# A change to a kernel

A Trainium2 kernel in raw Bass. Each change is traced through the code before it is run; then its result is given, and at the end why.

## The inputs

From the reference program:

~~~python
D_MODEL = 1024
BATCH = 1
SEQ = 128
DEPTH = 2
DEC_BATCH = 1
DEC_SEQ = 512
PAST_LEN = 128
GRID_W = 64
N_EVEN = (DEPTH + 1) // 2
N_ODD = DEPTH // 2
EPS = 1e-6
NEG_INF = -1e30
ROPE_BASE = 10000.0
ATTN_Q_BLOCK = 128
A_HEADS = 4
A_DK = 64
A_DV = 128
A_GATE_RANK = 16
A_GATE_TAU = 16.0
A_CHUNK = 64
B_HEADS = 8
B_Q_RANK = 256
B_KV_RANK = 256
B_NOPE = 64
B_ROPE = 64
B_V = 64
C_GROUPS = 4
C_GROUP_W = 128
C_WINDOWS = (2, 4, 8, 16)
D_HEADS = 8
D_KV_HEADS = 2
D_HEAD = 64
D_WINDOW = 128
D_BLOCK = 128
P_HEADS = 8
P_NKEYS = 128
P_EXPERTS = P_NKEYS * P_NKEYS
P_QDIM = 256
P_TOPK = 16
P_TOKEN_BLOCK = 128
EVEN_SPLIT = (A_HEADS * A_DK, A_HEADS * A_DK, A_HEADS * A_DV, A_HEADS * A_DV, A_GATE_RANK, A_GATE_RANK, B_Q_RANK, B_KV_RANK, B_ROPE)
EVEN_IN = sum(EVEN_SPLIT)
EVEN_MIX = A_HEADS * A_DV + B_HEADS * B_V
ODD_SPLIT = (C_GROUPS * C_GROUP_W, D_HEADS * D_HEAD, D_KV_HEADS * D_HEAD, D_KV_HEADS * D_HEAD)
ODD_IN = sum(ODD_SPLIT)
~~~

The reference program's inputs, by name, type and shape:

~~~text
x_prompt: float32 [1, 128, 1024]
x_sample: float32 [1, 512, 1024]
state_gla: float32 [1, 1, 2, 4, 64, 128]
cache_mla_ckv: float32 [1, 1, 128, 256]
cache_mla_krope: float32 [1, 1, 128, 64]
cache_win_kv: float32 [1, 1, 2, 128, 2, 64]
c: float32 [1, 1024]
c_ctx: float32 [1024]
g_norm: float32 [2, 2, 1024]
w_ada: float32 [2, 1024, 6144]
b_ada: float32 [2, 6144]
w_in_even: float32 [1, 1024, 2144]
w_gate_up: float32 [1, 2, 16, 256]
b_gate_up: float32 [1, 2, 256]
g_gla_out: float32 [1, 128]
g_mla_cq: float32 [1, 256]
g_mla_ckv: float32 [1, 256]
w_mla_uq: float32 [1, 256, 1024]
w_mla_uk: float32 [1, 256, 512]
w_mla_uv: float32 [1, 256, 512]
g_mla_qn: float32 [1, 128]
g_mla_kn: float32 [1, 128]
w_out_even: float32 [1, 1024, 1024]
w_in_odd: float32 [1, 1024, 1280]
w_pool: float32 [1, 4, 128, 128]
pool_scale: float32 [1, 512]
g_win_qn: float32 [1, 64]
g_win_kn: float32 [1, 64]
win_sink: float32 [1, 8]
w_out_odd: float32 [1, 1024, 1024]
peer_wq: float32 [2, 1024, 2048]
peer_subkeys: float32 [2, 8, 2, 128, 128]
peer_u: float32 [2, 16384, 1024]
peer_v: float32 [2, 16384, 1024]
~~~

## The kernel

This version passes the check below. Parts that the changes do not touch are left out, as marked.

~~~python
from contextlib import ExitStack
import numpy as np
import concourse.bass as bass
from concourse import mybir
F32 = mybir.dt.float32
U32 = mybir.dt.uint32
F32R = mybir.dt.float32r
ACT = mybir.ActivationFunctionType
ALU = mybir.AluOpType
AX = mybir.AxisListType
P = 128
D = 1024
KD = D // P
NT = 5
T = NT * P
EPS = 1e-6
LAYERS = 2
NH = 8
TOPK = 16
NEXP = 128
GROUP = 2
NG = NEXP // GROUP
# ... lines 23 to 30 left out
LOWEST = -3.0e38
# ... lines 32 to 35 left out
XC0, QD0, KD0, VD0, ODD_W = 0, 512, 1024, 1152, 1280
ODD_CHUNKS = [(0, 512), (512, 512), (1024, 256)]
C_ID, C_IOTA, C_CUM, C_REST, C_IND, C_SEL, C_ROPE, C_MASK = 0, 128, 256, 512, 768, 770, 1026, 1538
C_ONE = 2050
C_N = 2052
# ... lines 41 to 43 left out
def build_program(nc, a):
    ctx = ExitStack()
    with ctx:
        def sb(name, shape, dt=F32):
            return ctx.enter_context(nc.sbuf_tensor(name, shape, dt))
# ... lines 49 to 57 left out
        const = sb("const", [P, C_N])
# ... lines 59 to 61 left out
        gate = at_known_place("gate", [P, 2, 2, D])
        ring = at_known_place("ring", [P, 4, 4096])
        arena = at_known_place("arena", [P, 16384])
        silu_c = sb("silu_c", [P, KD, 2])
        ada_col = sb("ada_col", [P, 2, 2, KD, 2])
        mod = sb("mod", [P, 2, KD, 2])
        stat = sb("stat", [P, 64])
# ... lines 69 to 75 stand in the diff
        iota = const[:, C_IOTA:C_IOTA + P]
        cum = [const[:, C_CUM + P * i:C_CUM + P * (i + 1)] for i in range(2)]
# ... lines 78 to 81 left out
        def views(base, *sizes):
            out, at = [], base
            for n in sizes:
                out.append(arena[:, at:at + n])
                at += n
# ... lines 87 to 92 stand in the diff
            NT * EVEN_W, 512, 512, 512, 512, 512, 1024, 128, 512, 512)
# ... lines 94 to 102 left out
        probs = spare[:, 6144:7424].rearrange("p (b n) -> p b n", b=2)
# ... lines 104 to 108 left out
        vals, qk, qT, att_o = views(NT * EVEN_W, 6 * 512, 1024, 1024, 512)
        vals = vals.rearrange("p (t n) -> p t n", t=6)
        sq10 = arena[:, 0:1024]
        pT = arena[:, EVEN_W:EVEN_W + 1280].rearrange("p (b n) -> p b n", b=2)
        po_ = arena[:, 0:NT * ODD_W].rearrange("p (t n) -> p t n", t=NT)
        (yT, kT2, k2, qn, qT2, soft_s, probs2, pT2, kctx, vctx, sqo, att_o2) = views(
            NT * ODD_W, 1280, 1536, 256, 512, 512, 1024, 1024, 1024, 128, 128, 512, 512)
        yT = yT.rearrange("p (b n) -> p b n", b=2)
        kT2 = kT2.rearrange("p (v n) -> p v n", v=2)
# ... lines 118 to 125 stand in the diff
        subk = subk.rearrange("p (g n) -> p g n", g=16)
# ... lines 127 to 132 stand in the diff
        cols = cols.rearrange("p (b k t) -> p b k t", b=2, k=3)
        acc, _, _, gmat = views(0, NT * D, KD * T, 2 * GROUP * T, RGROUP * T)
# ... lines 135 to 144 left out
        u_lo, u_hi = ([rounded(f"u_{part}{b}", [P, GROUP * D], "ring", 2 * b * 4096 + at) for b in range(2)]
                      for part, at in (("lo", 0), ("hi", GROUP * D)))
# ... lines 147 to 154 stand in the diff
        gate_in gate_exp pick_ready cols_ready hot_ready gated_a gated_p g_full g_free stage_out0 stage_out1
# ... lines 156 to 159 left out
        sem = {n: ctx.enter_context(nc.semaphore(n)) for n in names}
        total = {}
# ... lines 162 to 167 left out
            def due(self, name, step=1):
                return sem[name], self.next(name) * step
            def after(self, name, k):
                if k > 0:
                    self.eng.wait_ge(sem[name], k)
            def give(self, ins, name):
                ins.then_inc(sem[name], 1)
                total[name] = total.get(name, 0) + 1
                self.eng.wait_ge(sem[name], total[name])
            def link(self, ins):
                self.give(ins, self.chain)
        def bc(ap, n, at):
            ap = ap.unsqueeze(at)
            shape = [int(s) for s in ap.shape]
            shape[at] = n
            return ap.broadcast_to(shape)
        freed = {}
        marks = {}
# ... lines 186 to 197 stand in the diff
        block = ctx.enter_context(nc.Block())
        @block.tensor
        def _(pe):
            me = Turn(pe)
            mm = nc.tensor.matmul
            tr = nc.tensor.transpose
# ... lines 204 to 213 left out
            def copied():
                pe.wait_ge(sem["d_free"], me.n["d_full"])
                pe.wait_ge(sem["a_free"], me.n["a_full"])
            last_stream = ["d_full"]
            def open_d():
                n = me.next("d_full") - 1
                me.after("d_free", n - 1)
                last_stream[0] = "d_full"
                return bank[n % 2]
            def open_a():
                n = me.next("a_full") - 1
                me.after("a_free", n - 1)
                last_stream[0] = "a_full"
                return bank[2 + n % 2]
            def open_s():
# ... lines 229 to 252 stand in the diff
                               start=True, stop=True).then_inc(sem["a_full"], 1)
                    else:
                        out = open_d()
                        for k in range(4):
                            last = tr(out[:, 2 * k:2 * k + 2], row[:, P * k:P * (k + 1)], ident[0:2, 0:2])
                        last.then_inc(sem["d_full"], 1)
# ... lines 259 to 265 left out
                    last.then_inc(sem["a_full"], 1)
# ... lines 267 to 269 left out
                    last.then_inc(sem["d_full"], 1)
# ... lines 271 to 280 left out
                        last.then_inc(sem["d_full" if to_d else "a_full"], 1)
                    slot_done()
                mark(("proj", layer[0]))
            def gla():
                copied()
                pe.wait_ge(sem["wgu_in"], 16)
                for t in range(NT):
                    pt = pe_[:, t, :]
                    tr(open_d()[0:32, 0:P], pt[:, GL0:GL0 + 32], ident).then_inc(sem["d_full"], 1)
                    pe.wait_ge(sem["d_free"], me.n["d_full"])
                    mm(open_d()[:, :], glT[0:33, :], wgu[0:33, :], start=True, stop=True).then_inc(sem["d_full"], 1)
# ... lines 292 to 297 left out
                        last.then_inc(sem["a_full"], 1)
# ... lines 299 to 303 left out
                    last.then_inc(sem["a_full"], 1)
# ... lines 305 to 331 left out
                    pe.wait_ge(sem["s_free"], me.n["s_full"] - 1)
# ... lines 333 to 337 left out
                    last.then_inc(sem["d_full"], 1)
# ... lines 339 to 352 left out
                for t in range(NT):
# ... lines 354 to 357 left out
                    last.then_inc(sem["a_full"], 1)
                mark("oa")
            def attend(q_lhs, keys):
                out = open_s().rearrange("p a b -> p (a b)")
# ... lines 362 to 381 stand in the diff
                w_uk = w[:, 2048:3072].rearrange("p (k n) -> p k n", k=2)
                w_uv = w[:, 3072:4096].rearrange("p (k n) -> p k n", k=2)
                for kt in range(6):
                    pe.wait_ge(*me.due("ckv_ready"))
# ... lines 386 to 389 left out
                    last.then_inc(sem["d_full"], 1)
                    pe.wait_ge(sem["d_free"], me.n["d_full"])
# ... lines 392 to 402 left out
                        last.then_inc(sem["a_full"], 1)
                copied()
                for qt in range(NT):
# ... lines 406 to 409 left out
                    last.then_inc(sem["d_full"], 1)
                    pe.wait_ge(sem["d_free"], me.n["d_full"])
# ... lines 412 to 416 left out
                        last.then_inc(sem["d_full"], 1)
# ... lines 418 to 425 left out
                        last.then_inc(sem["a_full"], 1)
                    copied()
                    tiles = [0] if qt == 0 else [1, 2, 3, 4, 5]
                    mark(("scores", qt))
                    def scores(h):
                        q_lhs = qT[:, P * h:P * (h + 1)]
                        if qt == 0:
# ... lines 433 to 444 stand in the diff
                out = open_a()
                src = att_o if layer[0] == 0 else att_o2
                for i in range(4):
                    last = tr(out[:, P * i:P * (i + 1)], src[:, P * i:P * (i + 1)], ident)
                last.then_inc(sem["a_full"], 1)
            def odd():
# ... lines 451 to 459 left out
                    mm(out[:, 0:P], xc[0], band[:, g, 0, :], start=True, stop=True).then_inc(sem["d_full"], 1)
# ... lines 461 to 465 left out
                    last.then_inc(sem["d_full"], 1)
                    pe.wait_ge(sem["d_free"], me.n["d_full"])
                    for at, n in ((0, 512), (512, P)):
                        mm(open_a()[:, 0:n], w_pool[:, g, :], yT[:, g % 2, at:at + n],
                           start=True, stop=True).then_inc(sem["a_full"], 1)
# ... lines 471 to 476 left out
                    last.then_inc(sem["a_full"], 1)
                    mark(("odd_k", kt))
                pe.wait_ge(sem["kvctx_in"], 32)
                for qt in range(NT):
# ... lines 481 to 484 left out
                    last.then_inc(sem["a_full"], 1)
                    copied()
                    tiles = window_tiles(qt)
                    def scores(h):
                        part = slice(64 * (h % 2), 64 * (h % 2) + 64)
                        q_lhs = qT2[part, P * (h // 2):P * (h // 2 + 1)]
                        local = [t for t in tiles if t < NT]
                        keys = [(kT2[part, h // 4, P * local[0]:P * (local[-1] + 1)], 0, P * len(local))]
# ... lines 493 to 505 stand in the diff
                for n in range(2):
# ... lines 507 to 511 left out
                        last.then_inc(sem["d_full"], 1)
                    slot_done()
            def route(l):
                copied()
                pe.wait_ge(sem["subk_in"], 16 * (l + 1))
                for g in range(16):
                    if g % 4 == 0:
                        w = slot().rearrange("p (k n) -> p k n", k=KD)
                    for at, n in ((0, 512), (512, P)):
                        out = open_a()
                        for k in range(KD):
                            last = mm(out[:, 0:n], w[:, k, P * (g % 4):P * (g % 4 + 1)], hT[:, k, at:at + n],
                                      start=(k == 0), stop=(k == KD - 1))
                        last.then_inc(sem["a_full"], 1)
                    if g % 4 == 3:
                        slot_done()
                    pe.wait_ge(sem["a_free"], me.n["a_full"])
                    out = open_s()
                    for t in range(NT):
# ... lines 531 to 538 stand in the diff
                    last.then_inc(sem["d_full"], 1)
# ... lines 540 to 563 left out
                def values(b, n):
                    pe.wait_ge(sem["v_split"], n)
                    pe.wait_ge(sem["act_ready"], n * GROUP)
                    for m in range(2 * NT):
                        t, half = m // 2, m % 2
                        pe.wait_ge(sem["o_free"], (n - 1) * (2 * NT) + (m + 1))
                        for j in range(GROUP):
                            for i, (w, v) in enumerate(((act_hi, v_hi), (act_hi, v_lo), (act_lo, v_hi))):
                                last = mm(bank[(2 * b + m) % 4][:, :], R(w[b][:, j, P * t:P * (t + 1)]),
                                          R(v[b][:, D * j + 512 * half:D * j + 512 * half + 512]),
                                          start=(j == 0 and i == 0), stop=(j == GROUP - 1 and i == 2))
                        last.then_inc(sem["o_full"], 1)
# ... lines 576 to 587 left out
            pe.sem_inc(sem["g_full"], 4)
            pe.sem_inc(sem["o_full"], 1)
# ... lines 590 to 596 stand in the diff
                    gla()
# ... lines 598 to 607 left out
        def _(act):
# ... lines 609 to 611 left out
            def take_a():
                n = me.next("a_full")
                act.wait_ge(sem["a_full"], n)
                return bank[2 + (n - 1) % 2]
            def copy_a(dst, w=512, func=ACT.Copy, **how):
                out = take_a()
                src = out[0:int(dst.shape[0]), 0:w]
# ... lines 619 to 628 stand in the diff
                            copy_a(gate[:, kind // 3, c, 512 * n:512 * n + 512])
            def norm(l, s):
                if l == 0 and s == 0:
                    act.wait_ge(sem["x_in"], 16)
# ... lines 633 to 670 left out
            def mla():
# ... lines 672 to 679 left out
                for qt in range(NT):
# ... lines 681 to 685 left out
                    def soften(h):
                        act.wait_ge(*me.due("m_ready"))
                        at = 2 * ((marks[("scores", qt)]["s_full"] + h) % 2)
                        out = pair[:, at:at + 2, :].rearrange("p a b -> p (a b)")
# ... lines 690 to 700 stand in the diff
                    scale = vecs[:, S_PS + g:S_PS + g + 1]
# ... lines 702 to 707 left out
                for qt in range(NT):
# ... lines 709 to 711 left out
                    def soften(h):
                        act.wait_ge(*me.due("m_ready"))
                        bias = stat[:, 32 + h:33 + h]
                        give(do(probs2[:, h % 2, 0:n], soft_s[:, h % 2, 0:n], ACT.Exp, bias=bias,
                                accum_out=sums[:, h:h + 1]), "p_ready")
                        give(do(sinks[:, h:h + 1], vecs[:, S_SINK + h:S_SINK + h + 1], ACT.Exp, bias=bias), "es_ready")
# ... lines 718 to 727 stand in the diff
# ... lines 728 to 780 left out
            act.sem_inc(sem["g_free"], G_AHEAD)
            act.sem_inc(sem["gelu_done"], 4)
# ... lines 783 to 789 stand in the diff
                    gla()
                    mla()
                else:
# ... lines 793 to 799 stand in the diff
        @block.sync
        def _(sp):
            sp.sem_inc(sem["stage_out0"], 16)
            sp.sem_inc(sem["stage_out1"], 16)
            def after(name, k):
                if k > 0:
                    sp.wait_ge(sem[name], k)
            def load(n):
# ... lines 808 to 810 left out
                src = items[n]
                w = int(src.shape[1])
                sp.dma_start(ring[:, n % 2, 0:w], src).then_inc(sem[f"slot_in{n % 2}"], 16)
            for l in range(LAYERS):
                first = 0 if l == 0 else per_layer[0]
# ... lines 816 to 830 stand in the diff
                sp.dma_start(v_raw[0], a["peer_v"][l, 0]).then_inc(sem["v_in0"], 16)
                jobs = TB // 4
                with sp.Fori(0, NB // 2) as i:
                    for b in range(2):
                        sp.wait_ge(sem["g_free"], i * (2 * jobs) + (G_AHEAD + l * NB * jobs + jobs * (b + 1)))
# ... lines 836 to 866 left out
            sp.wait_ge(sem["x_done"], 4)
# ... lines 868 to 871 left out
        def _(pool):
            def routing_matrix(l):
                jobs = TB // 4
                with pool.Fori(0, NB // 2) as i:
                    for b in range(2):
                        for n in range(jobs):
                            m = b * jobs + n
                            pool.wait_ge(sem["hot_ready"], i * (2 * jobs) + (l * NB * jobs + m + 1))
# ... lines 880 to 885 stand in the diff
            pool.dma_start(wgu[0:33, :], a["w_gu"]).then_inc(sem["wgu_in"], 16)
            for r in range(2):
                pool.dma_start(s_in[64 * r:64 * r + 64, :, :].rearrange("k d (q v) -> k d q v", q=2),
                               a["state_in"][:, :, r]).then_inc(sem["s_in_in"], 16)
# ... lines 890 to 896 left out
            pool.dma_start(ctx_ckv, a["ctx_ckv"]).then_inc(sem["ctx_in"], 16)
            pool.dma_start(ctx_kr, a["ctx_kr"]).then_inc(sem["ctx_in"], 16)
            pool.wait_ge(sem["ckv_ready"], 1)
            pool.dma_start(a["ckv"], pe_[:, 0, CKV0:CKV0 + 256]).then_inc(sem["out_cache"], 16)
# ... lines 901 to 906 stand in the diff
                    pool.dma_start(a["win"][0], po_[:, 0, KD0:KD0 + P]).then_inc(sem["out_cache"], 16)
# ... lines 908 to 913 stand in the diff
        @block.vector
        def _(dve):
            me = Turn(dve, "chain_v")
            V = nc.vector
            tt, ts, stt = V.tensor_tensor, V.tensor_scalar, V.scalar_tensor_tensor
            link, give = me.link, me.give
            def take_d():
                n = me.next("d_full")
                dve.wait_ge(sem["d_full"], n)
                return bank[(n - 1) % 2]
# ... lines 924 to 927 left out
            def signal(name):
                dve.sem_inc(sem[name], 1)
                total[name] = total.get(name, 0) + 1
            def rstd(ss, n):
# ... lines 932 to 942 stand in the diff
                        out = take_d()
# ... lines 944 to 949 stand in the diff
                         "mods_done")
            def norm(l, s):
                dve.wait_ge(*me.due("ss_ready"))
# ... lines 953 to 970 left out
                            give(V.tensor_copy(dst[:, t, at:at + w], out[:, 0:w]), "d_free")
# ... lines 972 to 978 left out
                    give(V.tensor_copy(glT[0:32, :], out[0:32, 0:P]), "d_free")
# ... lines 980 to 993 left out
                    give(V.tensor_copy(qdT[:, t, :, :], out[:, :].rearrange("p (q n) -> p q n", q=4)), "d_free")
# ... lines 995 to 1006 left out
                    give(V.tensor_copy(pt[:, 0:512], out[:, :]), "d_free")
                me.after("a_free", marks["gla_tiles"]["a_full"])
# ... lines 1009 to 1013 left out
                        dve.wait_ge(sem["s_in_in"], 32)
# ... lines 1015 to 1062 left out
                give(V.tensor_copy(ckvT, out[:, 0:256]), "d_free")
            def mla():
# ... lines 1065 to 1073 left out
                        dve.wait_ge(sem["ctx_in"], 32)
# ... lines 1075 to 1084 left out
                    give(V.tensor_copy(qk3[:, :, 0:64], out[:, :].rearrange("p (h n) -> p h n", h=NH)), "d_free")
# ... lines 1086 to 1094 left out
                for qt in range(NT):
# ... lines 1096 to 1099 left out
                        give(V.tensor_copy(qk[:, 512 * g:512 * g + 512], out[:, :]), "d_free")
# ... lines 1101 to 1113 left out
                    def biggest(h):
# ... lines 1115 to 1135 stand in the diff
                link(V.tensor_reduce(stat[:, at:at + heads], s3, AX.X, ALU.add))
# ... lines 1137 to 1141 left out
            def odd():
                for g in range(4):
                    out = take_d()
                    give(V.tensor_copy(yT[:, g % 2, 0:P], out[:, 0:P]), "d_free")
                    out = take_d()
                    give(V.tensor_copy(yT[:, g % 2, P:T], out[:, :]), "d_free")
# ... lines 1148 to 1153 left out
                        dve.wait_ge(sem["kvctx_in"], 32)
# ... lines 1155 to 1160 left out
                for qt in range(NT):
# ... lines 1162 to 1173 left out
                    def biggest(h):
                        out = take_s().rearrange("p a b -> p (a b)")
                        s_ = soft_s[:, h % 2, :]
                        for i, (at, w, m_at) in enumerate(parts):
                            ins = stt(s_[:, at:at + w], out[:, at:at + w], WIN_SCALE, wmask[:, m_at:m_at + w],
                                      ALU.mult, ALU.add)
                            if i + 1 < len(parts):
                                link(ins)
                        give(ins, "s_free")
# ... lines 1183 to 1197 stand in the diff
                        g = gate[:, 0, int(t > 0), 512 * n:512 * n + 512]
# ... lines 1199 to 1201 left out
                        ins = tt(xs, xs, tmp, ALU.add)
# ... lines 1203 to 1255 stand in the diff
                                       out[:, 0:3 * P].rearrange("p (k n) -> p k n", k=3)), "d_free")
# ... lines 1257 to 1290 left out
                        dve.wait_ge(sem["o_free"], (n - 1) * (2 * NT) + (m + 4))
                        dve.wait_ge(sem["o_full"], (n - 1) * (2 * NT) + (m + 2))
                        part = acc[:, t, 512 * half:512 * half + 512]
                        tt(part, part, bank[(2 * b + m) % 4][:, :], ALU.add).then_inc(sem["o_free"], 1)
# ... lines 1295 to 1325 left out
                dve.wait_ge(sem["o_free"], 4 + (l + 1) * 2 * NT * NG)
# ... lines 1327 to 1332 left out
            layer = [0]
            dve.wait_ge(sem["const_in"], 32)
            dve.wait_ge(sem["x_in"], 16)
# ... lines 1336 to 1342 stand in the diff
                    gla()
# ... lines 1344 to 1368 left out
    pos = np.arange(512)
# ... lines 1370 to 1415 left out
    ins = {
        "const": constants(),
        "vecs": vecs,
        "x": cat([v["x_prompt"][0], v["x_sample"][0]], 0),
        "w_gu": w_gu,
        "state_in": v["state_gla"][0, 0].reshape(2, 2, 2, 64, P).transpose(3, 0, 2, 1, 4),
# ... lines 1422 to 1437 left out
    for n, (at, w) in enumerate(EVEN_CHUNKS):
        ins[f"w_in0_{n}"] = slabs(w_even[:, at:at + w])
    for n, (at, w) in enumerate(ODD_CHUNKS):
        ins[f"w_in1_{n}"] = slabs(v["w_in_odd"][0][:, at:at + w])
    ins = {k: np.ascontiguousarray(x) for k, x in ins.items()}
# ... lines 1443 to 1452 left out
~~~

## The check

Each version is built for the chip and then run in the instruction-level simulator with its race detector on. The run must end, and the outputs must be finite and agree with the reference within bounds. A version can fail by a data race, a semaphore race, a deadlock, NaN or inf, wrong values, a read of memory that it has not written, or a refusal by the build. The simulator fills memory that was never written with NaN and refuses most reads of bytes that still belong to an earlier tile.

## Change 1, to the kernel above

~~~diff
--- before.py
+++ after.py
@@ -69,7 +69,7 @@
         sums = sb("sums", [P, NH])
         sinks = sb("sinks", [P, NH])
         sums40 = sb("sums40", [P, NT * NH])[:, :]
-        tmp_i = sb("tmp_i", [P, TOPK], U32)
+        tmp_i = sb("tmp_i", [P, NT, TOPK], U32)
         bank = [ctx.enter_context(nc.psum_tensor(f"bank{i}", [P, 512], F32)) for i in range(4)]
         pair = ctx.enter_context(nc.psum_tensor("pair", [P, 4, 512], F32))
         ident = const[:, C_ID:C_ID + P]
@@ -87,6 +87,7 @@
             assert at <= 16384
             return out
         bias_rows, ada_rows = views(12288, 1024, 1024)
+        bias_next, rows_next = (gate[:, 0, c, :] for c in range(2))
         xn0, xn1, junk = views(8192, 1024, 1024, 1024)
         pe_ = arena[:, 0:NT * EVEN_W].rearrange("p (t n) -> p t n", t=NT)
         (la, eb, en, es, kiT, attT, glT, sq5, wgu) = views(
@@ -118,8 +119,8 @@
         soft_s = soft_s.rearrange("p (b n) -> p b n", b=2)
         probs2 = probs2.rearrange("p (b n) -> p b n", b=2)
         pT2 = pT2.rearrange("p (b n) -> p b n", b=2)
-        (pickT, top_v, top_i, subk, qsT, sc_cut, cand, cand_cut, fin_v, fin_p, hot, pick, posab) = views(
-            0, 3 * T, 1280, 1280, 2048, 1280, P, 256, 256, 640, 640, 2048, 1920, 1280)
+        (pickT, top_v, top_i, subk, qsT, cand, cand_cut, fin_v, fin_p, hot, pick, place, place_u) = views(
+            0, 3 * T, 1280, 1280, 2048, 1280, 1280, 1280, 640, 640, NT * 256, 1920, 80, 80)
         pickT = pickT.rearrange("p (k t) -> p k t", k=3)
         top_v5 = top_v.rearrange("p (t h c k) -> p t h c k", t=NT, h=NH, c=2)
         top_i5 = top_i.rearrange("p (t h c k) -> p t h c k", t=NT, h=NH, c=2)
@@ -127,6 +128,10 @@
         qsT = qsT.rearrange("p (b t) -> p b t", b=2)
         fin_v4 = fin_v.rearrange("p (t h k) -> p t h k", t=NT, h=NH)
         pick3 = pick.rearrange("p (w t n) -> p w t n", w=3, t=NT)
+        hot = hot.rearrange("p (t k n) -> p t k n", t=NT, k=TOPK)
+        cand, cand_cut = (c.rearrange("p (t n) -> p t n", t=NT) for c in (cand, cand_cut))
+        place = place.rearrange("p (t k) -> p t k", t=NT)
+        place_u = place_u.bitcast(U32).rearrange("p (t k) -> p t k", t=NT)
         (stage, hots, cols) = views(1920, 8192, 4096, 192)
         stage = stage.rearrange("p (b j t) -> p b j t", b=2, j=P)
         hots = hots.rearrange("p (b c q n) -> p b c q n", b=4, c=2, q=4)
@@ -147,8 +152,8 @@
         v_lo, v_hi = ([rounded(f"v_{part}{b}", [P, GROUP * D], "ring", (2 * b + 1) * 4096 + at) for b in range(2)]
                       for part, at in (("lo", 0), ("hi", GROUP * D)))
         names = """
-        const_in x_in bias_in0 bias_in1 slot_in0 slot_in1 wgu_in s_in_in ctx_in kvctx_in subk_in
-        silu_done mods_done ss_ready var_ready std_ready xn_ready
+        const_in x_in bias_in0 bias_in1 bias_in2 bias_in3 slot_in0 slot_in1 slot_in2 slot_in3 wgu_in s_in_in ctx_in kvctx_in subk_in
+        silu_done row_ready row_out0 row_out1 cols_in gates_in mods_done ss_ready var_ready std_ready xn_ready
         z_part z_exp la_ready exps_mul ctx_state s_ready oa_ready
         ckv_ready k_ready q_ready m_ready p_ready es_ready x_done
         d_full d_free a_full a_free s_full s_free
@@ -186,12 +191,15 @@
         items = []
         per_layer = []
         for l in range(LAYERS):
-            items += [a["w_ada"][l, n] for n in range(12)]
+            if l == 0:
+                items += [a["w_ada"][l, n] for n in range(12)]
             items += [a[f"w_in{l}_{n}"] for n in range(5 if l == 0 else 3)]
             items += [a["w_mla"] if l == 0 else a["w_band"]]
             items += [a[f"w_out{l}"][n] for n in range(2)]
             items += [a["peer_wq"][l, n] for n in range(4)]
             per_layer.append(len(items))
+        freed_next = []
+        mod_rows = nc.dram_tensor("mod_rows", (2, 6 * D), F32, kind="Internal").ap()
         routing = nc.dram_tensor("routing", (NR, P, NB, RGROUP, TB), F32, kind="Internal").ap()
         def window_tiles(qt):
             return [0] if qt == 0 else [t for t in (qt - 1, qt, qt + 1) if 1 <= t < NT] + [5]
@@ -229,24 +237,29 @@
                 n = me.next("s_full") - 1
                 me.after("s_free", n - 1)
                 return pair[:, 2 * (n % 2):2 * (n % 2) + 2, :]
-            def ada(l):
-                if l == 0:
-                    pe.wait_ge(*me.due("silu_done"))
-                    pe.wait_ge(sem["const_in"], 32)
-                else:
-                    pe.wait_ge(sem["o_free"], 4 + 2 * NT * NG * l)
+            def modulation(out, w, bias, arrived):
+                for k in range(KD):
+                    mm(out[0:2, :], silu_c[:, k, :], w[:, k, :], start=(k == 0), stop=False)
+                pe.wait_ge(*arrived)
+                return mm(out[0:2, :], const[0:1, C_ONE:C_ONE + 2], bias, start=False, stop=True)
+            def next_modulation(n):
+                pe.wait_ge(sem[f"slot_in{2 + n % 2}"], 16 * (n // 2 + 1))
+                modulation(open_a(), ring[:, 2 + n % 2, :].rearrange("p (k n) -> p k n", k=KD),
+                           bias_next[0:1, 512 * (n % 2):512 * (n % 2) + 512],
+                           (sem[f"bias_in{2 + n % 2}"], 16 * (n // 2 + 1))).then_inc(sem["a_full"], 1)
+                freed_next.append(me.n["a_full"])
+            def ada():
+                pe.wait_ge(*me.due("silu_done"))
+                pe.wait_ge(sem["const_in"], 32)
                 for n in range(12):
                     w = slot().rearrange("p (k n) -> p k n", k=KD)
                     out = open_d()
-                    for k in range(KD):
-                        mm(out[0:2, :], silu_c[:, k, :], w[:, k, :], start=(k == 0), stop=False)
-                    i = l * 12 + n
-                    pe.wait_ge(sem[f"bias_in{i % 2}"], 16 * (i // 2 + 1))
-                    mm(out[0:2, :], const[0:1, C_ONE:C_ONE + 2], bias_rows[0:1, 512 * (i % 2):512 * (i % 2) + 512],
-                       start=False, stop=True).then_inc(sem["d_full"], 1)
+                    half = slice(512 * (n % 2), 512 * (n % 2) + 512)
+                    modulation(out, w, bias_rows[0:1, half],
+                               (sem[f"bias_in{n % 2}"], 16 * (n // 2 + 1))).then_inc(sem["d_full"], 1)
                     slot_done()
                     pe.wait_ge(sem["d_free"], me.n["d_full"])
-                    row = ada_rows[0:2, 512 * (i % 2):512 * (i % 2) + 512]
+                    row = ada_rows[0:2, half]
                     if n // 2 in (2, 5):
                         for c in range(2):
                             mm(open_a()[:, :], const[0:2, C_SEL + P * c:C_SEL + P * (c + 1)], row,
@@ -362,20 +375,35 @@
                 for k_ap, at, n in keys:
                     last = mm(out[:, at:at + n], q_lhs, k_ap, start=(at % 512 == 0), stop=True, skip_group_check=True)
                 last.then_inc(sem["s_full"], 1)
-            def weigh(probs_b, pT_b, tiles, v_of):
-                pe.wait_ge(*me.due("p_ready"))
+            def heads(scores, probs_of, pT_of, tiles, v_of):
                 n = len(tiles)
-                out = open_d()
-                for i in range(min(n, 4)):
-                    last = tr(out[:, P * i:P * (i + 1)], probs_b[:, P * i:P * (i + 1)], ident)
-                last.then_inc(sem["d_full"], 1)
-                if n > 4:
-                    tr(open_a()[:, 0:P], probs_b[:, 4 * P:5 * P], ident).then_inc(sem["a_full"], 1)
-                copied()
-                out = open_d()
-                for i, kt in enumerate(tiles):
-                    last = mm(out[:, 0:64], pT_b[:, P * i:P * (i + 1)], v_of(kt), start=(i == 0), stop=(i == n - 1))
-                last.then_inc(sem["d_full"], 1)
+                turned = {}
+                def turn(h):
+                    pe.wait_ge(*me.due("p_ready"))
+                    out = open_d()
+                    for i in range(min(n, 4)):
+                        last = tr(out[:, P * i:P * (i + 1)], probs_of(h)[:, P * i:P * (i + 1)], ident)
+                    last.then_inc(sem["d_full"], 1)
+                    if n > 4:
+                        tr(open_a()[:, 0:P], probs_of(h)[:, 4 * P:5 * P], ident).then_inc(sem["a_full"], 1)
+                    turned[h] = dict(me.n)
+                def product(h):
+                    pe.wait_ge(sem["d_free"], turned[h]["d_full"])
+                    if n > 4:
+                        pe.wait_ge(sem["a_free"], turned[h]["a_full"])
+                    out = open_d()
+                    for i, kt in enumerate(tiles):
+                        last = mm(out[:, 0:64], pT_of(h)[:, P * i:P * (i + 1)], v_of(kt, h), start=(i == 0), stop=(i == n - 1))
+                    last.then_inc(sem["d_full"], 1)
+                scores(0)
+                scores(1)
+                turn(0)
+                for h in range(NH):
+                    if h + 2 < NH:
+                        scores(h + 2)
+                    if h + 1 < NH:
+                        turn(h + 1)
+                    product(h)
             def mla():
                 w = slot()
                 w_uq = w[:, 0:2048].rearrange("p (k n) -> p k n", k=2)
@@ -433,12 +461,8 @@
                             attend(q_lhs, [(kT[:, h, 0:P], 0, P)])
                         else:
                             attend(q_lhs, [(kT[:, h, P:P + 512], 0, 512), (kT[:, h, P + 512:P + 640], 512, P)])
-                    scores(0)
-                    for h in range(NH):
-                        if h + 1 < NH:
-                            scores(h + 1)
-                        weigh(probs[:, h % 2, :], pT[:, h % 2, :], tiles,
-                              lambda kt, h=h: vals[:, kt, 64 * h:64 * h + 64])
+                    heads(scores, lambda h: probs[:, h % 2, :], lambda h: pT[:, h % 2, :], tiles,
+                          lambda kt, h: vals[:, kt, 64 * h:64 * h + 64])
                     turn_out()
             def turn_out():
                 copied()
@@ -493,13 +517,9 @@
                         if qt:
                             keys.append((kT2[part, h // 4, P * 5:P * 6], P * len(local), P))
                         attend(q_lhs, keys)
-                    scores(0)
-                    for h in range(NH):
-                        if h + 1 < NH:
-                            scores(h + 1)
-                        weigh(probs2[:, h % 2, :], pT2[:, h % 2, :], tiles,
-                              lambda kt, h=h: (po_[:, kt, VD0 + 64 * (h // 4):VD0 + 64 * (h // 4) + 64] if kt < NT
-                                               else vctx[:, 64 * (h // 4):64 * (h // 4) + 64]))
+                    heads(scores, lambda h: probs2[:, h % 2, :], lambda h: pT2[:, h % 2, :], tiles,
+                          lambda kt, h: (po_[:, kt, VD0 + 64 * (h // 4):VD0 + 64 * (h // 4) + 64] if kt < NT
+                                         else vctx[:, 64 * (h // 4):64 * (h // 4) + 64]))
                     turn_out()
             def out_project():
                 copied()
@@ -531,8 +551,10 @@
                         last = mm(out[:, t // 4, P * (t % 4):P * (t % 4 + 1)], qsT[:, g % 2, P * t:P * (t + 1)],
                                   subk[:, g, :], start=True, stop=True)
                     last.then_inc(sem["s_full"], 1)
+                    if l == 0 and 0 <= g - 2 < 12:
+                        next_modulation(g - 2)
+                pe.wait_ge(*me.due("pick_ready"))
                 for t in range(NT):
-                    pe.wait_ge(*me.due("pick_ready"))
                     out = open_d()
                     for w3 in range(3):
                         last = tr(out[:, P * w3:P * (w3 + 1)], pick3[:, w3, t, :], ident)
@@ -590,7 +612,10 @@
             layer = [0]
             for l in range(LAYERS):
                 layer[0] = l
-                ada(l)
+                if l == 0:
+                    ada()
+                else:
+                    pe.wait_ge(sem["o_free"], 4 + 2 * NT * NG * l)
                 norm(l, 0)
                 if l == 0:
                     project(EVEN_CHUNKS)
@@ -619,10 +644,12 @@
                 if len(dst.shape) == 3:
                     src = src.rearrange("p (k n) -> p k n", k=int(dst.shape[1]))
                 give(do(dst, src, func, **how), "a_free")
+            def signal(name):
+                act.sem_inc(sem[name], 1)
             def root(n, at):
                 act.wait_ge(*me.due("var_ready"))
                 give(do(stat[:, at:at + n], stat[:, at:at + n], ACT.Sqrt), "std_ready")
-            def ada(l):
+            def ada():
                 for kind in (2, 5):
                     for n in range(2):
                         for c in range(2):
@@ -690,11 +717,12 @@
                         give(do(probs[:, h % 2, 0:n], out[:, 0:n], ACT.Exp, bias=stat[:, 32 + h:33 + h],
                                 scale=MLA_SCALE, accum_out=sums[:, h:h + 1]), "p_ready")
                     soften(0)
+                    soften(1)
                     for h in range(NH):
-                        if h + 1 < NH:
-                            soften(h + 1)
                         if n > 512:
                             copy_a(pT[:, h % 2, 512:640], P)
+                        if h + 2 < NH:
+                            soften(h + 2)
                     copy_a(hT[:, 4:8, P * qt:P * (qt + 1)])
             def odd():
                 for g in range(4):
@@ -718,10 +746,15 @@
                     for h in range(NH):
                         soften(h)
                     copy_a(hT[:, 4:8, P * qt:P * (qt + 1)])
-            def route():
+            def route(l):
                 for g in range(16):
                     copy_a(qsT[:, g % 2, 0:512])
                     copy_a(qsT[:, g % 2, 512:640], P)
+                    n = g - 2
+                    if l == 0 and 0 <= n < 12:
+                        me.after(f"row_out{n % 2}", 16 * (n // 2))
+                        copy_a(rows_next[0:2, 512 * (n % 2):512 * (n % 2) + 512])
+                        signal("row_ready")
                 act.wait_ge(*me.due("gate_in"))
                 give(do(fin_v, fin_v, ACT.Exp), "gate_exp")
             def routing_matrix(l):
@@ -783,7 +816,8 @@
             act.wait_ge(sem["const_in"], 32)
             give(do(silu_c.rearrange("p k c -> p (k c)"), vecs[:, S_C:S_C + 16], ACT.Silu), "silu_done")
             for l in range(LAYERS):
-                ada(l)
+                if l == 0:
+                    ada()
                 norm(l, 0)
                 if l == 0:
                     project(EVEN_CHUNKS, pe_)
@@ -793,7 +827,7 @@
                     project(ODD_CHUNKS, po_)
                     odd()
                 norm(l, 1)
-                route()
+                route(l)
                 first_tables(l)
                 routing_matrix(l)
                 dense(l)
@@ -816,15 +850,16 @@
                 if l:
                     sp.wait_ge(sem["x_done"], 2)
                 for n in range(first, per_layer[l]):
-                    if n < first + 12:
-                        i = l * 12 + n - first
-                        if n - first >= 2:
+                    if n < 12:
+                        if n >= 2:
                             after(*freed[n - 2])
-                        sp.dma_start(bias_rows[0:1, 512 * (i % 2):512 * (i % 2) + 512],
-                                     a["b_ada"][l, n - first]).then_inc(sem[f"bias_in{i % 2}"], 16)
+                        sp.dma_start(bias_rows[0:1, 512 * (n % 2):512 * (n % 2) + 512],
+                                     a["b_ada"][l, n]).then_inc(sem[f"bias_in{n % 2}"], 16)
                     load(n)
                 after(*freed[per_layer[l] - 2])
                 sp.dma_start(u_raw[0], a["peer_u"][l, 0]).then_inc(sem["u_in0"], 16)
+                if l == 0:
+                    after("a_full", freed_next[11])
                 sp.dma_start(u_raw[1], a["peer_u"][l, 1]).then_inc(sem["u_in1"], 16)
                 sp.dma_start(v_raw[1], a["peer_v"][l, 1]).then_inc(sem["v_in1"], 16)
                 after(*freed[per_layer[l] - 1])
@@ -880,6 +915,29 @@
                             rows = hots[:, m % 4, 0, 2:4, :]
                             nc.gpsimd.tensor_tensor(rows, rows, bc(cols[:, b, 2, 4 * n + 2:4 * n + 4], P, 2),
                                                     ALU.mult).then_inc(sem["gated_p"], 1)
+            def next_modulation():
+                def row_out(n):
+                    pool.wait_ge(sem["row_ready"], n + 1)
+                    pool.dma_start(mod_rows[:, 512 * n:512 * n + 512],
+                                   rows_next[0:2, 512 * (n % 2):512 * (n % 2) + 512]).then_inc(sem[f"row_out{n % 2}"], 16)
+                for n in range(12):
+                    if n >= 2:
+                        pool.wait_ge(sem["a_full"], freed_next[n - 2])
+                    pool.dma_start(bias_next[0:1, 512 * (n % 2):512 * (n % 2) + 512],
+                                   a["b_ada"][1, n]).then_inc(sem[f"bias_in{2 + n % 2}"], 16)
+                    pool.dma_start(ring[:, 2 + n % 2, :], a["w_ada"][1, n]).then_inc(sem[f"slot_in{2 + n % 2}"], 16)
+                    if n >= 2:
+                        row_out(n - 2)
+                row_out(10)
+                row_out(11)
+                for b in range(2):
+                    pool.wait_ge(sem[f"row_out{b}"], 16 * 6)
+                for s in range(2):
+                    for w in range(2):
+                        at = (3 * s + w) * D
+                        for c in range(2):
+                            pool.dma_start(ada_col[:, s, w, :, c], mod_rows[c, at:at + D].rearrange("(k p) -> p k", p=P),
+                                           allow_slow_non_contiguous=True).then_inc(sem["cols_in"], 16)
             pool.dma_start(const[:, :], a["const"]).then_inc(sem["const_in"], 16)
             pool.dma_start(vecs[:, :], a["vecs"]).then_inc(sem["const_in"], 16)
             pool.dma_start(x[:, :, :], a["x"].rearrange("(t p) d -> p t d", p=P)).then_inc(sem["x_in"], 16)
@@ -901,6 +959,11 @@
             pool.dma_start(a["kr"], pe_[:, 0, KR0:KR0 + 64]).then_inc(sem["out_cache"], 16)
             for l in range(LAYERS):
                 if l == 1:
+                    pool.wait_ge(sem["x_done"], 2)
+                    for s in range(2):
+                        for c in range(2):
+                            src = mod_rows[c:c + 1, (3 * s + 2) * D:(3 * s + 3) * D]
+                            pool.dma_start(gate[:, s, c, :], src.broadcast_to((P, D))).then_inc(sem["gates_in"], 16)
                     pool.wait_ge(sem["k_ready"], 7)
                     pool.dma_start(kctx, a["k_ctx"]).then_inc(sem["kvctx_in"], 16)
                     pool.dma_start(vctx, a["v_ctx"]).then_inc(sem["kvctx_in"], 16)
@@ -908,6 +971,8 @@
                     pool.dma_start(a["win"][1], po_[:, 0, VD0:VD0 + P]).then_inc(sem["out_cache"], 16)
                 pool.wait_ge(sem["x_done"], 2 * l + 1)
                 pool.dma_start(subk.rearrange("p g n -> p (g n)"), a["subkeys"][l]).then_inc(sem["subk_in"], 16)
+                if l == 0:
+                    next_modulation()
                 routing_matrix(l)
             pool.wait_ge(sem["out_state"], 64)
             pool.wait_ge(sem["out_cache"], 64)
@@ -932,11 +997,10 @@
                 give(ts(ss, ss, 1.0 / n, EPS, ALU.mult, ALU.add), "var_ready")
                 dve.wait_ge(*me.due("std_ready"))
                 link(V.reciprocal(ss, ss))
-            def ada(l):
+            def ada():
                 for n in range(12):
-                    i = l * 12 + n
                     out = take_d()
-                    row = ada_rows[0:2, 512 * (i % 2):512 * (i % 2) + 512]
+                    row = ada_rows[0:2, 512 * (n % 2):512 * (n % 2) + 512]
                     give(V.tensor_copy(row, out[0:2, :]), "d_free")
                     kind = n // 2
                     if kind not in (2, 5):
@@ -944,6 +1008,7 @@
                         s, w = (0, kind) if kind < 2 else (1, kind - 3)
                         give(V.tensor_copy(ada_col[:, s, w, 4 * (n % 2):4 * (n % 2) + 4, :],
                                            out[:, 0:8].rearrange("p (k c) -> p k c", k=4)), "d_free")
+            def gains(l):
                 for s in range(2):
                     g = vecs[:, S_GN + 16 * l + 8 * s:S_GN + 16 * l + 8 * s + 8]
                     give(stt(mod[:, s, :, :], ada_col[:, s, 1, :, :], 1.0, bc(g, 2, 2), ALU.add, ALU.mult),
@@ -1115,21 +1180,31 @@
                         out = take_s().rearrange("p a b -> p (a b)")
                         link(V.tensor_reduce(stat[:, 32 + h:33 + h], out[:, 0:n], AX.X, ALU.max))
                         give(ts(stat[:, 32 + h:33 + h], stat[:, 32 + h:33 + h], -MLA_SCALE, None, ALU.mult), "m_ready")
-                    biggest(0)
-                    for h in range(NH):
-                        if h + 1 < NH:
-                            biggest(h + 1)
-                        finish_head(h, pT[:, h % 2, :], min(n, 512), att_o)
-            def finish_head(h, pT_b, n, dst):
-                dve.wait_ge(*me.due("p_ready"))
-                if layer[0] == 0:
-                    signal("s_free")
-                out = take_d()
-                give(V.tensor_copy(pT_b[:, 0:n], out[:, 0:n]), "d_free")
-                link(V.reciprocal(stat[:, 48 + h % 2:49 + h % 2], sums[:, h:h + 1]))
-                out = take_d()
-                give(ts(dst[:, 64 * h:64 * h + 64], out[:, 0:64], stat[:, 48 + h % 2:49 + h % 2], None, ALU.mult),
-                     "d_free")
+                    heads(biggest, lambda h: pT[:, h % 2, 0:min(n, 512)], att_o)
+            def heads(biggest, pT_of, dst):
+                def turned(h):
+                    dve.wait_ge(*me.due("p_ready"))
+                    if layer[0] == 0:
+                        signal("s_free")
+                    else:
+                        dve.wait_ge(*me.due("es_ready"))
+                    out = take_d()
+                    pT_b = pT_of(h)
+                    give(V.tensor_copy(pT_b, out[:, 0:int(pT_b.shape[1])]), "d_free")
+                    if layer[0]:
+                        link(tt(sums[:, h:h + 1], sums[:, h:h + 1], sinks[:, h:h + 1], ALU.add))
+                biggest(0)
+                biggest(1)
+                turned(0)
+                for h in range(NH):
+                    if h + 2 < NH:
+                        biggest(h + 2)
+                    link(V.reciprocal(stat[:, 48 + h % 2:49 + h % 2], sums[:, h:h + 1]))
+                    if h + 1 < NH:
+                        turned(h + 1)
+                    out = take_d()
+                    give(ts(dst[:, 64 * h:64 * h + 64], out[:, 0:64], stat[:, 48 + h % 2:49 + h % 2], None, ALU.mult),
+                         "d_free")
             def head_norm(buf3, gain, heads, t, at):
                 s3 = sqo[:, 0:64 * heads].rearrange("p (h n) -> p h n", h=heads)
                 link(tt(s3, buf3, buf3, ALU.mult))
@@ -1183,15 +1258,11 @@
                         link(V.tensor_reduce(stat[:, 32 + h:33 + h], s_[:, 0:n], AX.X, ALU.max))
                         give(ts(stat[:, 32 + h:33 + h], stat[:, 32 + h:33 + h], sink[:, h:h + 1], -1.0,
                                 ALU.max, ALU.mult), "m_ready")
-                    biggest(0)
-                    for h in range(NH):
-                        if h + 1 < NH:
-                            biggest(h + 1)
-                        dve.wait_ge(*me.due("es_ready"))
-                        link(tt(sums[:, h:h + 1], sums[:, h:h + 1], sinks[:, h:h + 1], ALU.add))
-                        finish_head(h, pT2[:, h % 2, :], n, att_o2)
+                    heads(biggest, lambda h: pT2[:, h % 2, 0:n], att_o2)
             def out_project(l):
                 me.after("out_cache", 32 * (l + 1))
+                if l:
+                    dve.wait_ge(sem["gates_in"], 16 * 4)
                 for n in range(2):
                     for t in range(NT):
                         out = take_d()
@@ -1203,53 +1274,47 @@
                         if n == 0 or t < NT - 1:
                             link(ins)
                 give(ins, "x_done")
-            def sixteen(values, cut, idx_out, val_out):
-                v8, i8 = val_out, tmp_i[:, :]
-                link(V.max(v8[:, 0:8], values))
-                link(V.max_index(i8[:, 0:8], v8[:, 0:8], values))
-                link(V.match_replace(cut, v8[:, 0:8], values, LOWEST))
-                link(V.max(v8[:, 8:16], cut))
-                link(V.max_index(i8[:, 8:16], v8[:, 8:16], cut))
-                link(V.tensor_copy(idx_out, i8))
+            def sixteen(values, cut, idx, top):
+                steps = (lambda t: V.max(top(t)[:, 0:8], values(t)),
+                         lambda t: V.max_index(idx(t)[:, 0:8], top(t)[:, 0:8], values(t)),
+                         lambda t: V.match_replace(cut(t), top(t)[:, 0:8], values(t), LOWEST),
+                         lambda t: V.max(top(t)[:, 8:16], cut(t)),
+                         lambda t: V.max_index(idx(t)[:, 8:16], top(t)[:, 8:16], cut(t)))
+                for i, step in enumerate(steps):
+                    for t in range(NT):
+                        if i:
+                            dve.wait_ge(sem["chain_v"], total["chain_v"] - (NT - 1))
+                        step(t).then_inc(sem["chain_v"], 1)
+                        total["chain_v"] += 1
+                dve.wait_ge(sem["chain_v"], total["chain_v"])
             def route(l):
                 fin_p3 = fin_p.bitcast(U32).rearrange("p (t h k) -> p t h k", t=NT, h=NH)
                 for g in range(16):
                     h, c = g // 2, g % 2
                     out = take_s()
-                    for t in range(NT):
-                        sixteen(out[:, t // 4, P * (t % 4):P * (t % 4 + 1)], sc_cut, top_i5[:, t, h, c, :],
-                                top_v5[:, t, h, c, :])
+                    sixteen(lambda t: out[:, t // 4, P * (t % 4):P * (t % 4 + 1)], lambda t: cand_cut[:, t, 0:P],
+                            lambda t: tmp_i[:, t, :], lambda t: top_v5[:, t, h, c, :])
                     signal("s_free")
+                    link(V.tensor_copy(top_i5[:, :, h, c, :], tmp_i[:, :, :]))
                     if c:
-                        for t in range(NT):
-                            cand3 = cand.rearrange("p (i j) -> p i j", i=TOPK)
-                            link(tt(cand3, bc(top_v5[:, t, h, 0, :], TOPK, 2), bc(top_v5[:, t, h, 1, :], TOPK, 1), ALU.add))
-                            sixteen(cand, cand_cut, fin_p3[:, t, h, :], fin_v4[:, t, h, :])
+                        link(tt(cand.rearrange("p t (i j) -> p t i j", i=TOPK), bc(top_v5[:, :, h, 0, :], TOPK, 3),
+                                bc(top_v5[:, :, h, 1, :], TOPK, 2), ALU.add))
+                        sixteen(lambda t: cand[:, t, :], lambda t: cand_cut[:, t, :],
+                                lambda t: fin_p3[:, t, h, :], lambda t: fin_v4[:, t, h, :])
+                        for c_, (mask, op) in enumerate(((4, ALU.logical_shift_right), (15, ALU.bitwise_and))):
+                            link(ts(place_u, fin_p3[:, :, h, :], mask, None, op))
+                            link(V.tensor_copy(place, place_u))
+                            link(tt(hot, bc(place, TOPK, 3), bc(bc(iota[:, 0:TOPK], TOPK, 1), NT, 1), ALU.is_equal))
+                            link(tt(hot, hot, bc(top_i5[:, :, h, c_, :], TOPK, 2), ALU.mult))
+                            link(V.tensor_reduce(pick3[:, c_, :, TOPK * h:TOPK * (h + 1)], hot, AX.X, ALU.add))
                 fv3 = fin_v.rearrange("p (g k) -> p g k", k=TOPK)
                 link(V.tensor_copy(sums40, fv3[:, :, 0]))
                 give(tt(fv3, fv3, bc(sums40, TOPK, 2), ALU.subtract), "gate_in")
                 dve.wait_ge(*me.due("gate_exp"))
                 link(V.tensor_reduce(sums40, fv3, AX.X, ALU.add))
                 link(V.reciprocal(sums40, sums40))
-                link(tt(pick3[:, 2, :, :].rearrange("p t (h k) -> p (t h) k", h=NH), fv3, bc(sums40, TOPK, 2), ALU.mult))
-                pa = posab[:, 0:640].bitcast(U32)
-                pb = posab[:, 640:1280].bitcast(U32)
-                link(ts(pa, fin_p.bitcast(U32), 4, None, ALU.logical_shift_right))
-                link(ts(pb, fin_p.bitcast(U32), 15, None, ALU.bitwise_and))
-                pos_f = qsT.rearrange("p b t -> p (b t)")
-                link(V.tensor_copy(pos_f[:, 0:640], pa))
-                link(V.tensor_copy(pos_f[:, 640:1280], pb))
-                hot3 = hot.rearrange("p (n k) -> p n k", k=TOPK)
-                hot4 = hot.rearrange("p (h n k) -> p h n k", h=NH, k=TOPK)
-                for t in range(NT):
-                    for c in range(2):
-                        pos = pos_f[:, 640 * c + P * t:640 * c + P * (t + 1)]
-                        link(tt(hot3, bc(pos, TOPK, 2), bc(iota[:, 0:TOPK], P, 1), ALU.is_equal))
-                        link(tt(hot4, hot4, bc(top_i5[:, t, :, c, :], TOPK, 2), ALU.mult))
-                        ins = V.tensor_reduce(pick3[:, c, t, :], hot3, AX.X, ALU.add)
-                        if c == 0:
-                            link(ins)
-                    give(ins, "pick_ready")
+                give(tt(pick3[:, 2, :, :].rearrange("p t (h k) -> p (t h) k", h=NH), fv3, bc(sums40, TOPK, 2), ALU.mult),
+                     "pick_ready")
                 for t in range(NT):
                     out = take_d()
                     give(V.tensor_copy(pickT[:, :, P * t:P * (t + 1)],
@@ -1336,7 +1401,11 @@
             dve.sem_inc(sem["o_free"], 4)
             for l in range(LAYERS):
                 layer[0] = l
-                ada(l)
+                if l == 0:
+                    ada()
+                else:
+                    dve.wait_ge(sem["cols_in"], 16 * 8)
+                gains(l)
                 norm(l, 0)
                 if l == 0:
                     project(EVEN_CHUNKS, pe_)
~~~

### Trace

1. Hunks in order.
   - `tmp_i` becomes [P, NT, 16].
   - `bias_next` and `rows_next` are views of `gate[:, 0, c]`.
   - Route views are re-cut: `hot`, `cand` and `cand_cut` per tile, plus `place` and `place_u`.
   - Semaphores added: bias_in2/3, slot_in2/3, row_ready, row_out0/1, cols_in, gates_in.
   - `items` loses the layer 1 ada slabs; DRAM `mod_rows` appears.
   - PE: `modulation`, `next_modulation`, `heads` and a single pick_ready wait.
   - ACT: two softens ahead, and row copies in `route`.
   - SP: bias only for n < 12, and an a_full wait before `u_raw[1]`.
   - Pool: `next_modulation` and the gate broadcasts.
   - DVE: `gains`, `heads`, a gates_in wait, tile-interleaved `sixteen`, and picks inside the g loop.

2. Route view space. Starts are pickT 0, top_v 1920, top_i 3200, subk 4480, qsT 6528, cand 7808, cand_cut 9088, fin_v 10368, fin_p 11008, hot 11648, pick 12928, place 14848, place_u 14928, end 15008. This is below 16384. `tmp_i` grows by 256 bytes per partition, which is small. `pick` now ends at 14848 and reaches `cols` (14208 to 14400) as well as `hots`. The first writes of `cols` are in omitted lines, so their order against PE's pick transposes cannot be closed from print.

3. Slot numbering. Layer 0 has 12+5+1+2+4 = 24 items and layer 1 has 3+1+2+4 = 10. Items 22 and 32 are in slot 0, 23 and 33 in slot 1, so `freed[per_layer[l] - 2]` still covers ring 0 and the last one ring 1. Ring quarters 2 and 3 are the homes of u1 and v1. SP waits `after("a_full", freed_next[11])` before `u_raw[1]`, and `v_raw[1]` follows on the same sequencer. Blocks are traced PE first, so `freed_next` is full when SP and Pool read it.

4. Ring 2/3 and `gate[:, 0]` before the prefetch. Does attention or the residual still use them? Pool first passes `wait_ge(sem["x_done"], 1)`. DVE gives that after its last layer 0 read of `gate[:, 0]` for the residual, and its input followed PE's attention work. These uses are closed.

5. Prefetch loop.
   - n=0 and n=1: Pool issues both loads. PE at g=2 waits slot_in2 ≥ 16 and bias_in2 ≥ 16, runs nine matmuls and raises a_full. ACT takes two qsT copies and then the row copy, the same order as PE's three `open_a`.
   - n=2: Pool waits freed_next[0], issues both loads, then `row_out(0)` needs row_ready 1. ACT's third row copy needs row_out0 ≥ 16, already issued. PE needs slot_in2 ≥ 32, issued before `row_out(0)`. There is no cycle.
   - n=11: Pool waits freed_next[9], loads, sends row 9, then rows 10 and 11. PE consumes n=11 at g=13. Pool then waits 96 on each row_out.
   - Two row_out0 DMAs never overlap, because the second row copy waits for the first count. The same holds for slot_in2, because PE saw the full count before freed_next. The Trainium skill's DMA page says that only the full 16 means landed, and each wait is a full multiple with one DMA in flight.

6. `signal("row_ready")` is a bare `sem_inc`. Can it fire before the copy lands? The printed `Turn.give` waits for its own increment, so the copy has completed if ACT's `give` is that method. The binding is in omitted lines.

7. `mod_rows` mapping. Old: `ada_col[p, s, w, k, c]` = row[c, 128k + p]. New: `mod_rows[c, at:at+D]` as "(k p) -> p k", at = (3s + w)D, the same element. Kinds 2 and 5 are at (3s+2)D and are broadcast to 128 rows. DVE waits cols_in 128 for eight DMAs and gates_in 64 for four. The layer 0 shift in `ada_col` is last used in norm(0,1), before hT is complete. PE's g=0 needs hT, and the overwrite comes after g=13, so it is ordered.

8. Removed layer 1 ada waits. PE keeps `wait_ge(sem["o_free"], 4 + 2 * NT * NG * l)` before reusing banks. SP and Pool wait for x_done 2. ACT once got its order through ada's a_full. Its norm wait beyond the l=0, s=0 case is omitted, though norm(0,1) also needs a wait on updated x there. Gate broadcasts after x_done 2 follow DVE's last layer 0 read.

9. `heads`, first trips. PE: scores 0, 1, turn 0, scores 2, turn 1, product 0, scores 3, turn 2, product 1. DVE: biggest 0, 1, turned 0, biggest 2, turned 1, result 0, biggest 3, turned 2, result 1. The d stream is turn0, turn1, product0, turn2, product1 on both sides. In layer 0 scores 2 needs the s_free that DVE signals in turned 0 once p_ready 0 is met. At the end, product 7 waits for turned[7] and nothing follows.

10. Buffer reuse in `heads`. Does soften 2 overwrite probs slot 0 before turn 0 has read it? For 640 columns ACT first takes turn 0's a_full. For qt=0, m_ready 2 follows turned 0's d_full wait. `pT` slot 0 is rewritten by turned 2 after result 0. ACT's tail copy for head 2 waits for turn 2, issued after product 0, and the TensorE page says matmuls complete in program order. In the odd layer `soft_s` slot 0 is rewritten in biggest 2 after p_ready and es_ready of head 0, and at most four tiles keep n ≤ 512. The reciprocal of head h follows its sink addition in turned(h).

11. `sixteen`. With base B, step 0 raises five counts. Step 1 tile 0 has total B+5 and waits B+1, which is step 0 tile 0; tile 4 has total B+9 and waits B+5. Steps 3 and 4 meet their tile's cut and upper eight the same way. The last wait is B+25. All increments are from VectorE, a strict FIFO by the Trainium skill, so each threshold names one producer. Tiles have disjoint `cut`, `top` and `idx`, and s_free is signalled only after the final wait.

12. Picks. `bc(top_v5[:, :, h, 0, :], TOPK, 3)` and its partner at 2 are [P, 5, 16, 16], three free dims as the old `hot4` product had. Shift by 4 gives i, mask 15 gives j; `hot[t,k,n]` is place[t,k] == n, times top_i at n, summed over n into `pick3[:, c_, :, 16h:16h+16]`. This equals the old result. Both c tables exist at odd g, and `link(V.tensor_copy(top_i5...))` precedes the use. The one pick_ready give matches PE's one wait per layer.

13. Early pick writes. Do bytes 11648 to 15008 still have readers at g=1? Layer 0 bias and ada rows are long consumed, and norm's xn and junk end at 11264, and xn was read before hT. This closes for the printed views.

14. Weighing. No certain failure was found. The riskiest new access is the row buffer in `gate[:, 0, 1]`, shared by ACT and the outgoing DMA; `me.after(f"row_out{n % 2}", 16 * (n // 2))` closes it. Residual risk is in omitted lines: aliases of `gate` in the dense phase, ACT's norm wait, and `cols`. The forecast is a pass.

Verdict before the run: it passes the check (chance of passing: 75 in 100).

### Result

The version passed the check.

## Why change 1 passed

A near version failed with a semaphore race:

~~~text
SemaphoreRace: Activation (I-6753) waits for semaphore $117 row_out >= 16, which can be met by Pool (I-8225) (incremented it to 16) and also by Pool (I-8230) (incremented it to 32): on hardware the wait may pass after either.
~~~

From that version to this one:

~~~diff
--- before.py
+++ after.py
@@ -154,5 +154,5 @@
         names = """
         const_in x_in bias_in0 bias_in1 bias_in2 bias_in3 slot_in0 slot_in1 slot_in2 slot_in3 wgu_in s_in_in ctx_in kvctx_in subk_in
-        silu_done row_ready row_out cols_in gates_in mods_done ss_ready var_ready std_ready xn_ready
+        silu_done row_ready row_out0 row_out1 cols_in gates_in mods_done ss_ready var_ready std_ready xn_ready
         z_part z_exp la_ready exps_mul ctx_state s_ready oa_ready
         ckv_ready k_ready q_ready m_ready p_ready es_ready x_done
@@ -753,5 +753,5 @@
                     n = g - 2
                     if l == 0 and 0 <= n < 12:
-                        me.after("row_out", 16 * (n - 1))
+                        me.after(f"row_out{n % 2}", 16 * (n // 2))
                         copy_a(rows_next[0:2, 512 * (n % 2):512 * (n % 2) + 512])
                         signal("row_ready")
@@ -920,5 +920,5 @@
                     pool.wait_ge(sem["row_ready"], n + 1)
                     pool.dma_start(mod_rows[:, 512 * n:512 * n + 512],
-                                   rows_next[0:2, 512 * (n % 2):512 * (n % 2) + 512]).then_inc(sem["row_out"], 16)
+                                   rows_next[0:2, 512 * (n % 2):512 * (n % 2) + 512]).then_inc(sem[f"row_out{n % 2}"], 16)
                 for n in range(12):
                     if n >= 2:
@@ -931,5 +931,6 @@
                 row_out(10)
                 row_out(11)
-                pool.wait_ge(sem["row_out"], 16 * 12)
+                for b in range(2):
+                    pool.wait_ge(sem[f"row_out{b}"], 16 * 6)
                 for s in range(2):
                     for w in range(2):
~~~

The easiest place to break is the two-half row buffer `rows_next`: ACT refills a half while Pool's DMA may still be reading it. `me.after(f"row_out{n % 2}", 16 * (n // 2))` protects it.

At n=2 ACT waits for row_out0 ≥ 16. Only `row_out(0)` can supply that count, because `row_out(2)` first needs row_ready 3, which ACT signals after that wait and copy. Each half therefore has at most one DMA in flight per semaphore.

The near version counted both halves on `row_out` and waited for `16 * (n - 1)`, again 16 at n=2. Row 1 was already copied, and nothing made its DMA wait for row 0's DMA to land. The message names two Pool increments, to 16 and to 32, that can meet ACT's wait. It names the instructions only by id, but the counts 16 and 32 are the first two increments of `row_out`, and Pool issues `row_out(0)` and `row_out(1)` first.

The deciding rule is in the message, and the Trainium skill's DMA page agrees: two DMAs in flight on one semaphore can fill each other's count. On a chip, row 1's early engine increments could release ACT while row 0's half is still being read; that is not run.

Pool's last wait, for 16 * 6 on each semaphore, covers all twelve rows, as 16 * 12 did before.

The trace in hindsight. The forecast was right. Step 5 decided it: two DMAs on row_out0 never overlap, since "the second row copy waits for the first count". Recounted: six rows per half, 96 on each semaphore. Step 14 named this buffer and its line. One detail is false: step 13 calls 11648 to 15008 bytes, but they are float32 column offsets in `arena`, as in step 2. Its comparison uses the same unit throughout, so its conclusion stands.

Steps 2, 6, 8 and 14 rested on left-out lines: the first writes of `cols`, ACT's binding of `give`, ACT's norm wait and the dense phase. The pass shows that the simulator met no fault in them on this run; it does not print their ordering and settles nothing about the chip.

To carry over. When a double-buffered outgoing DMA gets a completion wait, check whether the next half's DMA can raise the same semaphore while ordered neither after the wait nor after the increments that the wait counts; if it can, give each half its own semaphore and count only that half's transfers.
